# Start-up rework: gain loading, input transposes over two PSUM bank pairs, bias-row DMAs and the early SP queue order

A Trainium2 kernel in raw Bass, reviewed for correctness before it was run.

## The reference

~~~python
import jax, jax.numpy as jnp
from jax import lax
import numpy as np
D_MODEL = 1024
BATCH = 1
SEQ = 1024
DEPTH = 2
N_META = 16
GRID_W = 64
N_MIXERS = 3
RMS_EPS = 1e-6
NA_HEADS = 16
NA_HEAD_DIM = D_MODEL // NA_HEADS
WIN_H = 8
WIN_W = 16
COL_QBLOCK = WIN_W
COL_KBLOCK = 2 * WIN_W
GQA_Q_HEADS = 16
GQA_KV_HEADS = 4
GQA_HEAD_DIM = D_MODEL // GQA_Q_HEADS
Q_BLOCK = 128
ROPE_THETA = 10000.0
ML_HEADS = 4
ML_QK_DIM = D_MODEL // (2 * ML_HEADS)
ML_V_DIM = D_MODEL // ML_HEADS
ML_CHUNK = 64
FFN_RAW = -(-8 * D_MODEL // 3)
FFN_HIDDEN = -(-FFN_RAW // 256) * 256
kernel_name = 'hybrid_natten_gqa_mlstm_encoder'
def rmsnorm(x, g):
    x32 = x.astype(jnp.float32)
    y = x32 * lax.rsqrt(jnp.mean(x32 * x32, axis=-1, keepdims=True) + RMS_EPS)
    return y.astype(x.dtype) * g
def swiglu(h, w1, w3, w2):
    return (jax.nn.silu(h @ w1) * (h @ w3)) @ w2
def neighbourhood_attention(h, w_qkv, rel_bias, meta_bias, w_o):
    b, l, d = h.shape
    t = l - N_META
    rows = t // GRID_W
    wh = min(WIN_H, rows)
    n_cb = GRID_W // COL_QBLOCK
    qkv = (h @ w_qkv).reshape(b, l, 3, NA_HEADS, NA_HEAD_DIM)
    q = qkv[:, :, 0] * (NA_HEAD_DIM ** -0.5)
    k = qkv[:, :, 1]
    v = qkv[:, :, 2]
    qm, km, vm = q[:, :N_META], k[:, :N_META], v[:, :N_META]
    qg = q[:, N_META:].reshape(b, rows, n_cb, COL_QBLOCK, NA_HEADS, NA_HEAD_DIM)
    kg = k[:, N_META:].reshape(b, rows, GRID_W, NA_HEADS, NA_HEAD_DIM)
    vg = v[:, N_META:].reshape(b, rows, GRID_W, NA_HEADS, NA_HEAD_DIM)
    q_cols = np.arange(GRID_W).reshape(n_cb, COL_QBLOCK)
    q_start = np.clip(q_cols - WIN_W // 2, 0, GRID_W - WIN_W)
    k_start = np.clip(np.arange(n_cb) * COL_QBLOCK - WIN_W // 2, 0, GRID_W - COL_KBLOCK)
    k_cols = k_start[:, None] + np.arange(COL_KBLOCK)
    kc = k_cols[:, None, :]
    col_ok = (kc >= q_start[..., None]) & (kc < q_start[..., None] + WIN_W)
    dc_idx = np.clip(kc - q_cols[..., None] + WIN_W - 1, 0, 2 * WIN_W - 2)
    bias_cols = rel_bias.astype(jnp.float32)[:, :, dc_idx]
    mb = meta_bias.astype(jnp.float32)
    def row_attend(args):
        r, q_row = args
        rs = jnp.clip(r - wh // 2, 0, rows - wh)
        k_rows = lax.dynamic_slice_in_dim(kg, rs, wh, axis=1)
        v_rows = lax.dynamic_slice_in_dim(vg, rs, wh, axis=1)
        k_blk = k_rows[:, :, k_cols]
        v_blk = v_rows[:, :, k_cols]
        s = jnp.einsum('bjqhd,bijkhd->bhjqik', q_row, k_blk).astype(jnp.float32)
        dr_idx = rs + jnp.arange(wh) - r + WIN_H - 1
        bias = jnp.transpose(bias_cols[:, dr_idx], (0, 2, 3, 1, 4))
        s = jnp.where(col_ok[:, :, None, :], s + bias[None], -jnp.inf)
        s = s.reshape(b, NA_HEADS, n_cb, COL_QBLOCK, wh * COL_KBLOCK)
        s_meta = jnp.einsum('bjqhd,bmhd->bhjqm', q_row, km).astype(jnp.float32) + mb[None, :, None, None, :]
        p = jax.nn.softmax(jnp.concatenate([s, s_meta], axis=-1), axis=-1).astype(h.dtype)
        p_win = p[..., :wh * COL_KBLOCK].reshape(b, NA_HEADS, n_cb, COL_QBLOCK, wh, COL_KBLOCK)
        p_meta = p[..., wh * COL_KBLOCK:]
        o = jnp.einsum('bhjqik,bijkhd->bjqhd', p_win, v_blk) + jnp.einsum('bhjqm,bmhd->bjqhd', p_meta, vm)
        return o.reshape(b, GRID_W, NA_HEADS * NA_HEAD_DIM)
    out_grid = lax.map(row_attend, (jnp.arange(rows), jnp.moveaxis(qg, 1, 0)))
    out_grid = jnp.moveaxis(out_grid, 0, 1).reshape(b, t, d)
    s_m = jnp.einsum('bqhd,bmhd->bhqm', qm, km).astype(jnp.float32) + mb[None, :, None, :]
    p_m = jax.nn.softmax(s_m, axis=-1).astype(h.dtype)
    out_meta = jnp.einsum('bhqm,bmhd->bqhd', p_m, vm).reshape(b, N_META, d)
    return jnp.concatenate([out_meta, out_grid], axis=1) @ w_o
def axial_rope_tables(l):
    t = l - N_META
    pos = jnp.arange(t, dtype=jnp.int32)
    zeros = jnp.zeros((N_META,), jnp.int32)
    row = jnp.concatenate([zeros, pos // GRID_W]).astype(jnp.float32)
    col = jnp.concatenate([zeros, pos % GRID_W]).astype(jnp.float32)
    sec = GQA_HEAD_DIM // 2
    freqs = 1.0 / (ROPE_THETA ** (jnp.arange(0, sec, 2, dtype=jnp.float32) / sec))
    ang_r = row[:, None] * freqs[None]
    ang_c = col[:, None] * freqs[None]
    return jnp.cos(ang_r), jnp.sin(ang_r), jnp.cos(ang_c), jnp.sin(ang_c)
def rotate_section(x, cos, sin):
    half = x.shape[-1] // 2
    x1, x2 = x[..., :half], x[..., half:]
    cos = cos[None, :, None, :].astype(x.dtype)
    sin = sin[None, :, None, :].astype(x.dtype)
    return jnp.concatenate([x1 * cos - x2 * sin, x2 * cos + x1 * sin], axis=-1)
def apply_axial_rope(x, tables):
    cos_r, sin_r, cos_c, sin_c = tables
    sec = x.shape[-1] // 2
    return jnp.concatenate([rotate_section(x[..., :sec], cos_r, sin_r),
                            rotate_section(x[..., sec:], cos_c, sin_c)], axis=-1)
def gqa_attention(h, w_qkv, q_norm, k_norm, w_o):
    b, l, d = h.shape
    t = l - N_META
    groups = GQA_Q_HEADS // GQA_KV_HEADS
    proj = h @ w_qkv
    nq = GQA_Q_HEADS * GQA_HEAD_DIM
    q = proj[..., :nq].reshape(b, l, GQA_Q_HEADS, GQA_HEAD_DIM)
    kv = proj[..., nq:].reshape(b, l, 2, GQA_KV_HEADS, GQA_HEAD_DIM)
    tables = axial_rope_tables(l)
    q = apply_axial_rope(rmsnorm(q, q_norm), tables) * (GQA_HEAD_DIM ** -0.5)
    k = apply_axial_rope(rmsnorm(kv[:, :, 0], k_norm), tables)
    v = kv[:, :, 1]
    def attend(qb):
        n = qb.shape[1]
        qb = qb.reshape(b, n, GQA_KV_HEADS, groups, GQA_HEAD_DIM)
        s = jnp.einsum('bqkgd,bskd->bkgqs', qb, k).astype(jnp.float32)
        p = jax.nn.softmax(s, axis=-1).astype(h.dtype)
        o = jnp.einsum('bkgqs,bskd->bqkgd', p, v)
        return o.reshape(b, n, GQA_Q_HEADS * GQA_HEAD_DIM)
    out_meta = attend(q[:, :N_META])
    qr = q[:, N_META:].reshape(b, t // Q_BLOCK, Q_BLOCK, GQA_Q_HEADS, GQA_HEAD_DIM)
    out_real = lax.map(attend, jnp.moveaxis(qr, 1, 0))
    out_real = jnp.moveaxis(out_real, 0, 1).reshape(b, t, d)
    return jnp.concatenate([out_meta, out_real], axis=1) @ w_o
def mlstm_scan(q, k, v, log_i, log_f):
    b, n, nh, dk = q.shape
    dv = v.shape[-1]
    nc = n // ML_CHUNK
    def chunk4(a):
        return a.reshape(b, nc, ML_CHUNK, nh, a.shape[-1]).transpose(1, 0, 3, 2, 4)
    def chunk3(a):
        return a.reshape(b, nc, ML_CHUNK, nh).transpose(1, 0, 3, 2)
    tril = jnp.tril(jnp.ones((ML_CHUNK, ML_CHUNK), dtype=bool))
    def step(carry, inp):
        c_mat, n_vec, m = carry
        qc, kc, vc, li, lf = inp
        bcum = jnp.cumsum(lf, axis=-1)
        dmat = jnp.where(tril, bcum[..., :, None] - bcum[..., None, :] + li[..., None, :], -jnp.inf)
        inter = bcum + m[..., None]
        m_t = jnp.maximum(inter, jnp.max(dmat, axis=-1))
        w_intra = jnp.exp(dmat - m_t[..., None])
        w_inter = jnp.exp(inter - m_t)
        s = jnp.einsum('bhtd,bhsd->bhts', qc, kc) * w_intra
        num = jnp.einsum('bhts,bhsv->bhtv', s, vc) + w_inter[..., None] * jnp.einsum('bhvd,bhtd->bhtv', c_mat, qc)
        den = jnp.sum(s, axis=-1) + w_inter * jnp.einsum('bhd,bhtd->bht', n_vec, qc)
        h_out = num / jnp.maximum(jnp.abs(den), jnp.exp(-m_t))[..., None]
        b_last = bcum[..., -1]
        g = b_last[..., None] - bcum + li
        m_new = jnp.maximum(b_last + m, jnp.max(g, axis=-1))
        decay = jnp.exp(b_last + m - m_new)
        wk = jnp.exp(g - m_new[..., None])
        c_new = decay[..., None, None] * c_mat + jnp.einsum('bhs,bhsv,bhsd->bhvd', wk, vc, kc)
        n_new = decay[..., None] * n_vec + jnp.einsum('bhs,bhsd->bhd', wk, kc)
        return (c_new, n_new, m_new), h_out
    init = (jnp.zeros((b, nh, dv, dk), jnp.float32), jnp.zeros((b, nh, dk), jnp.float32),
            jnp.zeros((b, nh), jnp.float32))
    _, hs = lax.scan(step, init, (chunk4(q), chunk4(k), chunk4(v), chunk3(log_i), chunk3(log_f)))
    return hs.transpose(1, 0, 3, 2, 4).reshape(b, n, nh, dv)
def mlstm_mixer(h, w_in, gate_bias, out_norm, w_o):
    b, l, d = h.shape
    f32 = jnp.float32
    nqk = ML_HEADS * ML_QK_DIM
    nv = ML_HEADS * ML_V_DIM
    proj = h @ w_in
    q = proj[..., :nqk].reshape(b, l, ML_HEADS, ML_QK_DIM).astype(f32)
    k = proj[..., nqk:2 * nqk].reshape(b, l, ML_HEADS, ML_QK_DIM).astype(f32) * (ML_QK_DIM ** -0.5)
    v = proj[..., 2 * nqk:2 * nqk + nv].reshape(b, l, ML_HEADS, ML_V_DIM).astype(f32)
    o_pre = proj[..., 2 * nqk + nv:2 * nqk + 2 * nv].astype(f32)
    gates = proj[..., 2 * nqk + 2 * nv:].reshape(b, l, 4, ML_HEADS).astype(f32) + gate_bias.astype(f32)
    log_i_f, log_f_f = gates[:, :, 0], jax.nn.log_sigmoid(gates[:, :, 1])
    log_i_b, log_f_b = gates[:, :, 2], jax.nn.log_sigmoid(gates[:, :, 3])
    pad = ML_CHUNK - N_META
    def pad4(a):
        return jnp.pad(a, ((0, 0), (pad, 0), (0, 0), (0, 0)))
    def pad3(a, val):
        return jnp.pad(a, ((0, 0), (pad, 0), (0, 0)), constant_values=val)
    def flip(a):
        return jnp.flip(a, axis=1)
    qp, kp, vp = pad4(q), pad4(k), pad4(v)
    h_fwd = mlstm_scan(qp, kp, vp, pad3(log_i_f, -jnp.inf), pad3(log_f_f, 0.0))
    h_bwd = flip(mlstm_scan(flip(qp), flip(kp), flip(vp), flip(pad3(log_i_b, -jnp.inf)), flip(pad3(log_f_b, 0.0))))
    h_sum = (h_fwd + h_bwd)[:, pad:]
    h_n = rmsnorm(h_sum, out_norm.reshape(ML_HEADS, ML_V_DIM)).reshape(b, l, nv)
    out = (jax.nn.sigmoid(o_pre) * h_n).astype(h.dtype)
    return out @ w_o
def setup_inputs(seed: int = 0) -> dict:
    key = jax.random.key(seed)
    ks = jax.random.split(key, 24)
    f32 = jnp.float32
    n_a = len(range(0, DEPTH, N_MIXERS))
    n_b = len(range(1, DEPTH, N_MIXERS))
    n_c = len(range(2, DEPTH, N_MIXERS))
    def w(k, shape, fan_in):
        return jax.random.normal(k, shape, f32) * (fan_in ** -0.5)
    def gain(k, shape):
        return 1.0 + 0.05 * jax.random.normal(k, shape, f32)
    gqa_cols = (GQA_Q_HEADS + 2 * GQA_KV_HEADS) * GQA_HEAD_DIM
    ml_cols = 2 * ML_HEADS * ML_QK_DIM + 2 * ML_HEADS * ML_V_DIM + 4 * ML_HEADS
    ib = 0.1 * jax.random.normal(ks[15], (n_c, 2, ML_HEADS), f32)
    fb = jnp.linspace(3.0, 6.0, ML_HEADS, dtype=f32) + 0.1 * jax.random.normal(ks[16], (n_c, 2, ML_HEADS), f32)
    c_gate_bias = jnp.stack([ib[:, 0], fb[:, 0], ib[:, 1], fb[:, 1]], axis=1)
    return {
        'x': jax.random.normal(ks[0], (BATCH, SEQ, D_MODEL), f32),
        'meta_tokens': jax.random.normal(ks[1], (N_META, D_MODEL), f32),
        'norm_mix': gain(ks[2], (DEPTH, D_MODEL)),
        'norm_ffn': gain(ks[3], (DEPTH, D_MODEL)),
        'norm_final': gain(ks[4], (D_MODEL,)),
        'a_w_qkv': w(ks[5], (n_a, D_MODEL, 3 * D_MODEL), D_MODEL),
        'a_rel_bias': 0.5 * jax.random.normal(ks[6], (n_a, NA_HEADS, 2 * WIN_H - 1, 2 * WIN_W - 1), f32),
        'a_meta_bias': 0.1 * jax.random.normal(ks[7], (n_a, NA_HEADS, N_META), f32),
        'a_w_o': w(ks[8], (n_a, D_MODEL, D_MODEL), D_MODEL),
        'b_w_qkv': w(ks[9], (n_b, D_MODEL, gqa_cols), D_MODEL),
        'b_q_norm': gain(ks[10], (n_b, GQA_HEAD_DIM)),
        'b_k_norm': gain(ks[11], (n_b, GQA_HEAD_DIM)),
        'b_w_o': w(ks[12], (n_b, D_MODEL, D_MODEL), D_MODEL),
        'c_w_in': w(ks[13], (n_c, D_MODEL, ml_cols), D_MODEL),
        'c_gate_bias': c_gate_bias,
        'c_out_norm': gain(ks[14], (n_c, ML_HEADS * ML_V_DIM)),
        'c_w_o': w(ks[17], (n_c, ML_HEADS * ML_V_DIM, D_MODEL), ML_HEADS * ML_V_DIM),
        'ffn_w1': w(ks[18], (DEPTH, D_MODEL, FFN_HIDDEN), D_MODEL),
        'ffn_w3': w(ks[19], (DEPTH, D_MODEL, FFN_HIDDEN), D_MODEL),
        'ffn_w2': w(ks[20], (DEPTH, FFN_HIDDEN, D_MODEL), FFN_HIDDEN),
    }
def reference(x, meta_tokens, norm_mix, norm_ffn, norm_final, a_w_qkv, a_rel_bias, a_meta_bias, a_w_o,
              b_w_qkv, b_q_norm, b_k_norm, b_w_o, c_w_in, c_gate_bias, c_out_norm, c_w_o,
              ffn_w1, ffn_w3, ffn_w2):
    b = x.shape[0]
    meta = jnp.broadcast_to(meta_tokens[None].astype(x.dtype), (b, N_META, x.shape[-1]))
    h = jnp.concatenate([meta, x], axis=1)
    for i in range(DEPTH):
        kind, j = i % N_MIXERS, i // N_MIXERS
        u = rmsnorm(h, norm_mix[i])
        if kind == 0:
            mix = neighbourhood_attention(u, a_w_qkv[j], a_rel_bias[j], a_meta_bias[j], a_w_o[j])
        elif kind == 1:
            mix = gqa_attention(u, b_w_qkv[j], b_q_norm[j], b_k_norm[j], b_w_o[j])
        else:
            mix = mlstm_mixer(u, c_w_in[j], c_gate_bias[j], c_out_norm[j], c_w_o[j])
        h = h + mix
        h = h + swiglu(rmsnorm(h, norm_ffn[i]), ffn_w1[i], ffn_w3[i], ffn_w2[i])
    return rmsnorm(h, norm_final)[:, N_META:]
_drawn_inputs = setup_inputs
def setup_inputs(seed=0):
    import zlib
    import numpy as np
    out = dict(_drawn_inputs(seed))
    spreads = {}
    factors = {'norm_mix': 3.271, 'a_meta_bias': 8.0, 'b_q_norm': 8.0, 'b_k_norm': 8.0}
    for name, (base, spread) in spreads.items():
        noise = np.random.default_rng([zlib.crc32(name.encode()), seed]).standard_normal(out[name].shape)
        drawn = base * np.exp(spread * noise) if base else spread * noise
        out[name] = __import__('jax').numpy.asarray(drawn.astype(out[name].dtype))
    for name, factor in factors.items():
        out[name] = (out[name] * factor).astype(out[name].dtype)
    return out
~~~

## The kernel before

This version passed the check below.

Parts that the change does not touch are left out, as marked.

~~~python
from contextlib import ExitStack
import numpy as np
import concourse.bass as bass
from concourse import mybir
from concourse.alu_op_type import AluOpType as ALU
F32 = mybir.dt.float32
F32R = mybir.dt.float32r
BF16 = mybir.dt.bfloat16
ACT = mybir.ActivationFunctionType
AX = mybir.AxisListType
P = 128
D = 1024
KC = D // P
GRID = 1024
META = 16
T = GRID + META
NB = 3
CW = 348
TP = NB * CW
BANKS = [(NB, CW), (2, 512)]
TOK = [TP, GRID]
TW = 9 * P
ROWS, COLS = 16, 64
HR = ROWS // 2
CB = 16
NJ = COLS // CB
WIN_R, WIN_C = 8, 16
WC = 32
K0 = [0, 8, 24, 32]
E0 = [16, 8, 8, 0]
WR = 12
SN = (WR + 1) * WC
KN = (ROWS + 2) * COLS
HD = 64
NH = 16
NPAIR = NH // 2
TILES = 18
VF = 5
FILL_AT = [3, 3, 2] * 3
PV_AT = [2, 5, 7, 8]
HID = 2816
FIT = HID // (2 * P)
EPS = 1e-6
NEG = 1e30
NG = 4
GH = NH // NG
QB = 512
NBP = GH * GRID // (2 * QB)
KT = 9
STEPS = NBP * KT
MT = GH * GRID // P
BT = MT // NBP
QW = GH * GRID
CLEARS = 2 * (4 + -(-QW // (2 * TP))) + 1
GQ_GROUPS = 10 * NG
V_AT = [1, 2, 3]
H_AT = [3, 5, 7, 10, 12, 14, 16, 19, 21, 23]
L_AT = [6, 13, 16, 22, 24]
O_AT = [3, 4]
SUM_AT = 2
ROW_AT = [6, 8]
OR = 5
PB = 6
LAG = 2
PADD = 5
DADD = 3
ARR, EW = 23, 48
# ... lines 68 to 80 left out
def build(nc, A, C, out):
    es = ExitStack()
    with es:
        def sem(name):
            return es.enter_context(nc.semaphore(name))
        def sb(name, shape, dt, stack=None):
            return (stack or es).enter_context(nc.sbuf_tensor(name, shape, dt))
        h_spill = nc.dram_tensor("h_spill", (P, KC, TP), F32, kind="Internal").ap()
        o_spill = nc.dram_tensor("o_spill", (P, KC, TP), F32, kind="Internal").ap()
        qkv_spill = nc.dram_tensor("qkv_spill", (NG, P, 3, TP), F32, kind="Internal").ap()
        bias_rows = nc.dram_tensor("bias_rows", (NH, CB, ARR, EW), F32, kind="Internal").ap()
        PS = es.enter_context(nc.psum_tensor("PS", [P, 8, 512], F32))
        D0, D1 = 0, 3
        OB = (5, 3)
        uh = sb("uh", [P, KC, TP], F32R)
        ul = sb("ul", [P, KC, TP], F32R)
        wraw = sb("wraw", [P, 2, 512], F32)
        wh = sb("wh", [P, 2, 512], F32R)
        wl = sb("wl", [P, 2, 512], F32R)
        rstd = sb("rstd", [P, TP], F32)
        ssq = sb("ssq", [P, TP], F32)
        ident = sb("ident", [P, P], F32)
        ones = sb("ones", [P, P], F32)
        gains = sb("gains", [P, 5, KC], F32)
        ssx = sb("ssx", [P, 9], F32)
        ssv = sb("ssv", [P, 9], F32)
        ssy = sb("ssy", [P, 9], F32)
        sst = sb("sst", [P, 9], F32)
        with ExitStack() as st_h:
            h = sb("h", [P, KC, TP], F32, st_h)
            with ExitStack() as st:
                xt = sb("xt", [P, 9, D], F32, st)
                sq_in = sb("sq_in", [P, 2, TP], F32, st)
            with ExitStack() as st:
                at = sb("at", [P, 2, TP], F32, st)
                gh = sb("gh", [P, 2, 2, TP], F32R, st)
                gl = sb("gl", [P, 2, 2, TP], F32R, st)
                sq_ffn = sb("sq_ffn", [P, 2, TP], F32, st)
                fin = sb("fin", [P, 2, D], F32, st)
            with ExitStack() as st:
# ... lines 121 to 124 left out
        with ExitStack() as st:
# ... lines 126 to 135 left out
            maskb = sb("maskb", [P, 2, NJ, WR * WC], BF16, st)
            mbn = sb("mbn", [P, NH, 2, WC], F32, st)
            mb_raw = sb("mb_raw", [P, NH * META], F32, st)
            vt = sb("vt", [P, TILES, P], F32, st)
            biasb = sb("biasb", [P, 2, 2, 2, WR * EW], F32, st)
        with ExitStack() as st:
            cosb = sb("cosb", [P, TP], F32, st)
# ... lines 143 to 153 left out
            tkv = sb("tkv", [P, TW], F32, st)
            uhf = uh[:, :, :].rearrange("p k t -> p (k t)")
            ulf = ul[:, :, :].rearrange("p k t -> p (k t)")
            qh = [sb("qh0", [P, QW], F32R, st)[:, :], uhf[:, 0:QW]]
            qx = [sb("qx0", [P, QW], F32R, st)[:, :], ulf[:, 0:QW]]
            ks = [sb("ks0", [P, TW], F32R, st)[:, :], uhf[:, QW:QW + TW]]
            kx = [sb("kx0", [P, TW], F32R, st)[:, :], uhf[:, QW + TW:QW + 2 * TW]]
            vg = [sb("vg0", [P, KT, HD], F32, st), sb("vg1", [P, KT, HD], F32, st)]
            pf = sb("pf", [P, PB, 2, QB], F32, st)
            accp = sb("accp", [P, 2, QB], F32, st)
            accd = sb("accd", [P, 2, QB], F32, st)
            nmx = sb("nmx", [P, BT], F32R, st)
            rcp = sb("rcp", [P, QB], F32, st)
            ob2 = sb("ob2", [P, 2, TP], F32, st)
        s_id = sem("ident_loaded")
        s_const = sem("gains_loaded")
        s_raw = [sem("raw_slot0_loaded"), sem("raw_slot1_loaded")]
        s_rawk = [sem("raw_slot0_k_loaded"), sem("raw_slot1_k_loaded")]
        s_whi = sem("weight_hi_made")
        s_wrd = sem("weight_ready")
        s_un = sem("unit_multiplied")
        s_df = sem("group_read")
        s_dv = sem("sum_inverted")
        s_car = sem("tile_waits_over")
        s_sq = sem("square_made")
        s_uh = sem("u_hi_made")
        s_ur = sem("u_ready")
        s_acc = sem("squares_added")
        s_ssq = sem("squares_summed")
        s_st = sem("stat_done")
        s_rt = sem("root_taken")
        s_rs = sem("rstd_ready")
        s_nw = sem("refinement_step")
        s_qsp = [sem(f"qkv_chunk{c}_spilled") for c in range(3)]
        s_qld = sem("qkv_loaded")
        s_vt = sem("gqa_v_transposed")
        s_xl = [sem(f"x_tile{i}_loaded") for i in range(9)]
        s_xt = sem("x_transposed")
        s_xra = sem("x_bank6_read")
        s_xrb = sem("x_bank7_read")
        s_pad = sem("pad_zeroed")
        s_xsq = sem("x_tile_squared")
        s_rv = sem("token_mean_made")
        s_rb = sem("first_rstd_banks_read")
        s_silu = sem("silu_made")
        s_gh = sem("g_hi_made")
        s_gr = sem("g_ready")
        s_hsp = sem("h_spilled")
        s_hld = sem("h_loaded")
        s_osp = sem("o_spilled")
        s_old = [sem(f"o_buffer{i}_loaded") for i in range(OR)]
        s_oh = sem("o_hi_made")
        s_or = sem("o_ready")
        s_fs = sem("final_scaled")
        s_ft = sem("final_transposed")
# ... lines 209 to 211 left out
        U_NA, U_WO, U_FF, U_GQ = 0, [48, 264], [64, 280], 240
        G_NA, G_GQ = 1, 167
        G_WO, G_FF = [25, G_GQ + GQ_GROUPS], [34, G_GQ + GQ_GROUPS + 9]
        G_ST = [0, 33, 166, G_FF[1] - 1, G_FF[1] + 132]
        def kview(ap):
            return ap.rearrange("(k p) c -> p k c", p=P)
        w_qkv, w_qkv_b = kview(A["a_w_qkv"][0]), kview(A["b_w_qkv"][0])
        w_kv = w_qkv_b[:, :, NH * HD:].rearrange("p k (s c) -> p k s c", s=2)
        w_o = [kview(A["a_w_o"][0]), kview(A["b_w_o"][0])]
        w_1 = [kview(A["ffn_w1"][l]) for l in range(2)]
# ... lines 222 to 225 left out
        order = gqa_order()
        s_zero = sem("attention_memory_cleared")
        s_bfill = sem("bias_rows_filled")
        s_brow = sem("bias_rows_written")
        s_bload = [sem("bias_of_even_pair_loaded"), sem("bias_of_odd_pair_loaded")]
        s_na = sem("na_consts_loaded")
# ... lines 232 to 276 left out
        def _(sp):
            def fetch(n, slot, src):
                if not (isinstance(n, int) and n < 2):
                    sp.wait_ge(s_wrd, n - 1)
                if len(src.shape) == 4:
                    dst = wraw[:, slot, :].rearrange("p (k s c) -> p k s c", s=2, c=HD)
                    sp.dma_start(dst[:, :, 0, :], src[:, :, 0, :]).then_inc(s_rawk[slot], 16)
                    sp.dma_start(dst[:, :, 1, :], src[:, :, 1, :]).then_inc(s_raw[slot], 16)
                    return
                dst = wraw[:, slot, 0:src.shape[1] * P].rearrange("p (k c) -> p k c", c=P)
                sp.dma_start(dst, src).then_inc(s_raw[slot], 16)
            def fetch_chunk(n, w, c0):
                for j in range(2):
                    fetch(n + j, j, w[:, 4 * j:4 * j + 4, bass.ds(c0, P)])
            def fetch_up(n, l, it):
                for b in range(2):
                    fetch_chunk(n + 4 * b, w_1[l], 2 * P * it + P * b)
                    fetch_chunk(n + 4 * b + 2, w_3[l], 2 * P * it + P * b)
            def fetch_down(n, l, it):
                for m in range(KC):
                    fetch(n + m, m % 2, w_2[l][:, bass.ds(2 * it, 2), P * m:P * m + P])
            def fetch_ffn(l):
                fetch_up(U_FF[l], l, 0)
                with sp.Fori(0, FIT - 1) as i:
                    fetch_up(16 * i + (U_FF[l] + 8), l, i + 1)
                    fetch_down(16 * i + (U_FF[l] + 16), l, i)
                fetch_down(U_FF[l] + 168, l, FIT - 1)
            def fetch_wo(l, m0=0):
                with sp.Fori(m0, KC) as m:
                    fetch_chunk(2 * m + U_WO[l], w_o[l], P * m)
            def load_bias(p):
                if p < 2:
                    sp.wait_ge(s_brow, 16 * CB)
                else:
                    sp.wait_ge(s_bm, 34 * (p - 1))
                for hd in range(2):
                    for x in range(2):
                        for r in range(HR):
                            a0 = (7 if x else 11) - r
                            sp.dma_start(
                                biasb[CB * r:CB * r + CB, p % 2, hd, x, :].rearrange("p (a e) -> p a e", e=EW),
                                bias_rows[2 * p + hd, :, a0:a0 + WR, :]).then_inc(s_bload[p % 2], 16)
            sp.dma_start(ident[:, :], C["ident"]).then_inc(s_id, 16)
            for i in range(8):
                sp.dma_start(xt[:, i, :],
                             x_g[i % 2, :, CB * (i // 2):CB * (i // 2) + CB, :]).then_inc(s_xl[i], 16)
            sp.dma_start(xt[0:META, 8, :], A["meta_tokens"]).then_inc(s_xl[8], 16)
            fetch_chunk(0, w_qkv, 0)
            sp.wait_ge(s_pad, 3)
            sp.wait_ge(s_xra, 9)
            sp.wait_ge(s_xrb, 9)
            for m in range(KC):
                sp.dma_start(h_spill[:, m, :], h[:, m, :]).then_inc(s_hsp, 16)
            fetch_chunk(2, w_qkv, D)
            load_bias(0)
            load_bias(1)
            fetch_chunk(4, w_qkv, 2 * D)
            fetch_chunk(6, w_qkv, P)
            for p in range(NPAIR - 1):
                fetch_chunk(6 * p + 8, w_qkv, D + P * (p + 1))
                fetch_chunk(6 * p + 10, w_qkv, 2 * D + P * (p + 1))
                if p + 2 < NPAIR:
                    fetch_chunk(6 * p + 12, w_qkv, P * (p + 2))
                    load_bias(p + 2)
            fetch_chunk(U_WO[0], w_o[0], 0)
            fetch_wo(0, 1)
            fetch_ffn(0)
            with sp.Fori(0, NG) as g:
                for c in range(2):
                    fetch_chunk(6 * g + (U_GQ + 2 * c), w_qkv_b, 2 * P * g + P * c)
                for j in range(2):
                    fetch(6 * g + (U_GQ + 4 + j), j, w_kv[:, 4 * j:4 * j + 4, :, bass.ds(HD * g, HD)])
            for m in range(2):
                fetch_chunk(U_WO[1] + 2 * m, w_o[1], P * m)
            for g in range(NG):
                sp.wait_ge(s_gob, 2 * NBP * (g + 1))
                sp.dma_start(o_spill[:, 2 * g:2 * g + 2, :], ob2[:, :, :]).then_inc(s_osp, 16)
            fetch_wo(1, 2)
            fetch_ffn(1)
            for i in range(8):
                sp.wait_ge(s_fca, i + 1)
                sp.wait_ge(s_fcb, i + 1)
                sp.dma_start(out_g[i % 2, :, CB * (i // 2):CB * (i // 2) + CB, :],
                             fin[:, i % 2, :]).then_inc(s_out[i % 2], 16)
            for stored in s_out:
                sp.wait_ge(stored, 16 * 4)
        @block.gpsimd
        def _(po):
# ... lines 365 to 393 left out
            def split_unit(n):
                split(n, n % 2, n // 2 + 1)
            nc.gpsimd.memset(vt[:, :, :], 0.0).then_inc(s_zero, 1)
            po.wait_ge(s_pad, 3)
            for n in range(4):
                split_unit(n)
# ... lines 400 to 402 left out
            for t in (keys[:, :, :], q2[:, :, TP:TW], pb[:, :, :]):
                nc.gpsimd.memset(t, 0.0).then_inc(s_zero, 1)
            nc.gpsimd.memset(mbn[:, :, :, :], NEG).then_inc(s_zero, 1)
            split_unit(4)
            split_unit(5)
            nc.gpsimd.memset(ob[:, :], 0.0).then_inc(s_zero, 1)
            def strips(p):
                po.wait_ge(s_df, 3 * p + (G_NA + 3))
# ... lines 411 to 414 left out
                for j in range(NJ):
                    dst = vt[:, 4 * j:4 * j + 4, :].rearrange("p a (b c) -> p (a b) c", c=WC)
                    for b in range(NJ):
                        lo, hi = max(K0[j], CB * b), min(K0[j] + WC, CB * b + CB)
                        if lo < hi:
                            src = vals[:, 256 * b:256 * b + 256].rearrange("p (r c) -> p r c", c=CB)
                            nc.gpsimd.tensor_copy(dst[:, :, lo - K0[j]:hi - K0[j]],
                                                  src[:, :, lo - CB * b:hi - CB * b]).then_inc(s_vs, 1)
            def tile_bias(p, v, hd):
                n = TILES * p + 2 * v + hd
# ... lines 425 to 444 left out
            for p in range(NPAIR):
                for v in range(9):
# ... lines 447 to 449 left out
                    if p == 0 and v == 0:
                        split_unit(6)
                        po.wait_ge(s_bfill, 16)
                        strips(0)
                    if v in split_at and 6 * (p + 1) + split_at[v] < U_WO[0] + 2:
# ... lines 455 to 509 left out
        def _(pe):
# ... lines 511 to 529 left out
            def dense_of_new_u(n, k, need, l=0):
# ... lines 531 to 535 left out
                else:
                    spread_first()
                unit(n + 1, 1, D0, uhc, ulc, range(4, 8), False, True, l, KC * k)
            def spread(set_, w, x, l=0):
                nb, cw = BANKS[l]
                for c in range(nb):
                    mm = nc.tensor.matmul(PS[:, set_ + c, 0:cw], w, x[:, c * cw:(c + 1) * cw],
                                          start=True, stop=True)
                return mm
            def spread_first():
                pe.wait_ge(s_rs, 1)
                for i in range(9):
                    n = P if i < 8 else TP - GRID
                    mm = nc.tensor.matmul(PS[:, D1 + i // 4, P * (i % 4):P * (i % 4) + n],
                                          ssv[:, i:i + 1].to_broadcast([P, P]), ident[:, 0:n],
                                          start=True, stop=True)
                mm.then_inc(s_st, 1)
            def stat(k):
# ... lines 554 to 556 left out
            def ffn(l):
# ... lines 558 to 565 left out
                def down(n, g, k, par):
                    pe.wait_ge(s_gr, k)
                    xh, xl = [gh[:, par, b, :] for b in range(2)], [gl[:, par, b, :] for b in range(2)]
                    for m in range(KC):
                        pe.wait_ge(s_df, g + (m - 1))
                        unit(n + m, m % 2, D1 if m % 2 else D0, xh, xl, range(2), True, True, l)
                up(ub, gb, 1)
                with pe.Fori(0, FIT // 2) as i:
                    for s in range(2):
                        up(32 * i + (ub + 8 + 16 * s), 24 * i + (gb + 4 + 12 * s))
                        down(32 * i + (ub + 16 + 16 * s), 24 * i + (gb + 8 + 12 * s),
                             4 * i + (2 * FIT * l + 2 * s + 2), s)
                down(ub + 168, gb + 124, 2 * FIT * (l + 1), 0)
            def proj_out(l):
                ohc, olc = [oh[:, k, :] for k in range(KC)], [ol[:, k, :] for k in range(KC)]
                pe.wait_ge(s_df, G_WO[l])
                with pe.Fori(0, KC // 2) as i:
                    for b, set_ in ((0, D0), (1, D1)):
                        n = 4 * i + (U_WO[l] + 2 * b)
                        pe.wait_ge(s_df, 2 * i + (G_WO[l] + b - 1))
                        for j in range(2):
                            pe.wait_ge(s_or, KC * l + 4 * (j + 1))
                            unit(n + j, j, set_, ohc, olc, range(4 * j, 4 * j + 4), j == 0, j == 1, l)
            pe.wait_ge(s_id, 16)
            for i in range(9):
                n = P if i < 8 else META
                pe.wait_ge(s_xl[i], 16)
                for f in range(2):
                    if i:
                        pe.wait_ge(s_xrb if f else s_xra, i)
                    for c in range(4):
                        k = 4 * f + c
                        mm = nc.tensor.transpose(PS[:, 6 + f, c * n:(c + 1) * n],
                                                 xt[0:n, i, k * P:(k + 1) * P], ident[0:n, 0:n])
                    mm.then_inc(s_xt, 1)
            pe.wait_ge(s_pad, 3)
            def filler(n, c, need):
                slot, i = divmod(c, 4)
                if c == 0:
                    pe.wait_ge(s_df, need)
                if i == 0:
                    pe.wait_ge(s_wrd, n + slot + 1)
                a, b = wh[:, slot, P * i:P * i + P], wl[:, slot, P * i:P * i + P]
                for ti, (w, x) in enumerate(((a, uhc), (a, ulc), (b, uhc))):
                    for bk in range(NB):
                        mm = nc.tensor.matmul(PS[:, D0 + bk, 0:CW], w, x[c][:, bk * CW:(bk + 1) * CW],
                                              start=(c == 0 and ti == 0), stop=(c == 7 and ti == 2),
                                              skip_group_check=True)
                if i == 3:
                    mm.then_inc(s_un, 1)
            def scores(p, v):
# ... lines 617 to 621 left out
                for hd in range(2):
# ... lines 623 to 625 left out
                    if v < 8:
                        j, x = v // 2, v % 2
                        mm = nc.tensor.matmul(PS[:, 6 + hd, 0:SN], q, k[:, 5 * x:5 * x + WR + 1, K0[j]:K0[j] + WC],
                                              start=True, stop=True)
                    else:
                        mm = nc.tensor.matmul(PS[:, 6 + hd, 0:WC], q, k[:, 0, 0:WC], start=True, stop=True)
                    mm.then_inc(s_s, 1)
            def probs(p, v, vfills):
                for hd in range(2):
# ... lines 635 to 646 left out
                    else:
                        at_ = [WC, WC + 128, WC + 256, 0]
                    for c, a in enumerate(at_):
                        mm = nc.tensor.transpose(PS[:, 3 + hd, P * c:P * c + P], pb[:, n % 4, a:a + P], ident[:, :])
                    mm.then_inc(s_tf, 1)
            def v_fill(p, f, tiles_done):
# ... lines 653 to 768 left out
            def p_sums(n):
                pe.wait_ge(s_dacc, DADD * (n + 1))
                pe.wait_ge(s_mset, 2 * min(n + 2, NBP * NG))
                for e in range(2):
                    nc.tensor.matmul(PS[64 * e:64 * e + 64, 4, :], ones[:, 0:HD], accd[:, e, :],
                                     start=True, stop=True).then_inc(s_sum, 1)
            def v_by_key(g, f):
                pe.wait_ge(s_qld, 48 * g + 48)
# ... lines 777 to 795 left out
            def p_v(s):
# ... lines 797 to 801 left out
                for e in range(2):
                    nc.tensor.matmul(PS[64 * e:64 * e + 64, OB[n % 2], :], vg[par][:, kt, :],
                                     pf[:, s % PB, e, :], start=(kt == 0), stop=(kt == KT - 1),
                                     skip_group_check=True).then_inc(s_gpv, 1)
            for f in range(3):
                v_by_key(0, f)
# ... lines 808 to 851 left out
            for i in range(8):
                pe.wait_ge(s_fs, KC * (i // 4 + 1))
                for f in range(2):
                    if i:
                        pe.wait_ge(s_fcb if f else s_fca, i)
                    for c in range(4):
                        mm = nc.tensor.transpose(PS[:, 6 + f, P * c:P * c + P],
                                                 h[:, 4 * f + c, P * i:P * i + P], ident[:, :])
                    mm.then_inc(s_ft, 1)
        @block.scalar
        def _(act):
            def squares(k, m, buf, sem_, need):
# ... lines 864 to 868 left out
                if k < 4:
                    nc.scalar.activation(uh[:, m, 0:t], h[:, m, 0:t], ACT.Copy,
                                         scale=gains[:, k, m:m + 1]).then_inc(s_uh, 1)
            def root(k):
                act.wait_ge(s_df, G_ST[k] + 1)
                t = TOK[k // 3]
                nc.scalar.activation(ssq[:, 0:t], rstd[:, 0:t], ACT.Sqrt).then_inc(s_rt, 1)
            def ffn(l):
                gb = G_FF[l]
                def up(g, par):
                    for b in range(2):
                        act.wait_ge(s_df, g + (2 * b + 1))
                        nc.scalar.activation(at[:, b, 0:TOK[l]], at[:, b, 0:TOK[l]], ACT.Silu).then_inc(s_silu, 1)
                        act.wait_ge(s_df, g + (2 * b + 2))
                        nc.scalar.activation(gh[:, par, b, 0:TOK[l]], at[:, b, 0:TOK[l]], ACT.Copy).then_inc(s_gh, 1)
                up(gb, 0)
                with act.Fori(0, FIT // 2) as i:
# ... lines 886 to 892 left out
            def proj_out(l):
                act.wait_ge(s_osp, 16 * (KC + NG * l))
                for m in range(OR):
                    act.dma_start(oraw[:, m, :], o_spill[:, m, :]).then_inc(s_old[m], 16)
                for m in range(KC):
                    act.dma_start(h[:, m, :], h_spill[:, m, :]).then_inc(s_hld, 16)
                for m in range(KC):
                    turns = 2 if m % OR < KC - OR else 1
                    act.wait_ge(s_old[m % OR], 16 * (turns * l + m // OR + 1))
                    nc.scalar.activation(oh[:, m, 0:TOK[l]], oraw[:, m % OR, 0:TOK[l]], ACT.Copy).then_inc(s_oh, 1)
                    if 0 <= m - 1 < KC - OR:
                        act.wait_ge(s_or, KC * l + m)
                        act.dma_start(oraw[:, m - 1, :], o_spill[:, m - 1 + OR, :]).then_inc(s_old[m - 1], 16)
                for m in range(KC):
                    squares(2 * l + 1, m, sq_wo, s_df, G_WO[l] + m + 1)
                root(2 * l + 1)
            act.dma_start(gains[:, 0, :], A["norm_mix"][0].rearrange("(k p) -> p k", p=P),
                          allow_slow_non_contiguous=True).then_inc(s_const, 16)
            act.dma_start(gains[:, 1, :], A["norm_ffn"][0].rearrange("(k p) -> p k", p=P),
                          allow_slow_non_contiguous=True).then_inc(s_const, 16)
            act.dma_start(gains[:, 2, :], A["norm_mix"][1].rearrange("(k p) -> p k", p=P),
                          allow_slow_non_contiguous=True).then_inc(s_const, 16)
            act.dma_start(gains[:, 3, :], A["norm_ffn"][1].rearrange("(k p) -> p k", p=P),
                          allow_slow_non_contiguous=True).then_inc(s_const, 16)
            act.dma_start(gains[:, 4, :], A["norm_final"].rearrange("(k p) -> p k", p=P),
                          allow_slow_non_contiguous=True).then_inc(s_const, 16)
            def rel_bias(c):
                act.dma_start(bias_rows[:, c, 4:19, c + 1:c + 32], A["a_rel_bias"][0],
                              allow_slow_non_contiguous=True).then_inc(s_brow, 16)
            for i in range(9):
                n = P if i < 8 else META
                act.wait_ge(s_xt, 2 * i + 2)
                nc.scalar.activation(h[:, 4:8, P * i:P * i + n],
                                     PS[:, 7, 0:4 * n].rearrange("p (c n) -> p c n", n=n),
                                     ACT.Copy).then_inc(s_xrb, 1)
                if i == 0:
                    act.wait_ge(s_pad, 3)
                if i >= 2:
                    act.wait_ge(s_xsq, i - 1)
                act.wait_ge(s_xl[i], 16)
                nc.scalar.activation(sq_in[0:n, i % 2, 0:D], xt[0:n, i, :], ACT.Square,
                                     accum_out=ssx[0:n, i:i + 1]).then_inc(s_xsq, 1)
                if i == 0:
                    act.wait_ge(s_zero, 1)
                    act.dma_start(bias_rows.rearrange("h c a e -> (h c a e)").rearrange("(p n) -> p n", p=P),
                                  vt[:, :, :].rearrange("p a b -> p (a b)")[:, 0:NH * CB * ARR * EW // P]
                                  ).then_inc(s_bfill, 16)
                if i == 3:
                    act.wait_ge(s_bfill, 16)
                if 3 <= i <= 6:
                    for c in range(4 * (i - 3), 4 * (i - 2)):
                        rel_bias(c)
            act.wait_ge(s_const, 80)
            act.wait_ge(s_xra, 9)
            act.wait_ge(s_xrb, 9)
            def u_hi(m):
                nc.scalar.activation(uh[:, m, :], h[:, m, :], ACT.Copy,
                                     scale=gains[:, 0, m:m + 1]).then_inc(s_uh, 1)
            for m in range(4):
                u_hi(m)
            act.wait_ge(s_rv, 1)
            nc.scalar.activation(ssy[:, :], ssv[:, :], ACT.Sqrt).then_inc(s_rt, 1)
            for m in range(4, KC):
                u_hi(m)
            act.wait_ge(s_ur, KC)
            act.wait_ge(s_hsp, 16 * KC)
            act.dma_start(maskb[:, :, :, :], C["mask"]).then_inc(s_na, 16)
            act.dma_start(mb_raw[:, :], A["a_meta_bias"].rearrange("a h m -> a (h m)")
                          .partition_broadcast(P)).then_inc(s_na, 16)
            act.wait_ge(s_zero, 5)
            def key_order(p):
                act.wait_ge(s_df, 3 * p + (G_NA + 2))
                if p >= 2:
                    act.wait_ge(s_s, TILES * (p - 1))
                kp = keys[:, p % 2, :]
                grid = kp[:, COLS:COLS + GRID].rearrange("p (r j c) -> p r j c", j=NJ, c=CB)
                nc.scalar.activation(grid, ssq[:, 0:GRID].rearrange("p (j r c) -> p r j c", j=NJ, c=CB),
                                     ACT.Copy).then_inc(s_kn, 1)
                for row in (0, ROWS + 1):
                    for c0 in (8, 32):
                        nc.scalar.activation(kp[:, COLS * row + c0:COLS * row + c0 + META],
                                             ssq[:, GRID:T], ACT.Copy).then_inc(s_kn, 1)
            def exp(p, v, hd):
                n = TILES * p + 2 * v + hd
# ... lines 977 to 981 left out
            def t_copy(p, v, hd):
                n = TILES * p + 2 * v + hd
                act.wait_ge(s_tf, n + 1)
                if v == 8:
                    act.wait_ge(s_pv, 5 * p)
                    nc.scalar.activation(pm[:, hd, :], PS[:, 3 + hd, 0:P], ACT.Copy).then_inc(s_th, 1)
                    return
                j, x = v // 2, v % 2
# ... lines 990 to 993 left out
                nc.scalar.activation(pt[:, j % 2, hd, :, P * x:P * x + P],
                                     PS[:, 3 + hd, :].rearrange("p (c n) -> p c n", n=P), ACT.Copy).then_inc(s_th, 1)
            def o_copy(p, i):
                act.wait_ge(s_pv, 5 * p + (2, 4, 5)[i])
                if i == 0 and p:
                    act.wait_ge(s_osp, 16 * p)
                n = 512 if i < 2 else META
                nc.scalar.activation(ob[:, 512 * i:512 * i + n], PS[:, 5, 0:n], ACT.Copy).then_inc(s_ob, 1)
            def o_spilled(p):
                act.wait_ge(s_ob, 3 * p + 3)
                act.dma_start(o_spill[:, p, :], ob[:, :]).then_inc(s_osp, 16)
            def v_copy3(p, f):
# ... lines 1006 to 1008 left out
                nc.scalar.activation(vx[:, 4 * f:4 * f + n, :], PS[:, 3, 0:P * n].rearrange("p (t d) -> p t d", t=n),
                                     ACT.Copy).then_inc(s_vca, 1)
            key_order(0)
            act.wait_ge(s_zero, 6)
            for p in range(NPAIR):
                for v in range(9):
# ... lines 1015 to 1070 left out
            def set_max(n, e):
# ... lines 1072 to 1074 left out
                act.wait_ge(s_mrow, 2 * n + e + 1)
                nc.scalar.activation(qx[g % 2][64:65, q0:q0 + QB], PS[64:65, 4, :], ACT.Copy).then_inc(s_mset, 1)
            def hi_part(g, par, n):
                if n == 0:
                    act.wait_ge(s_qld, 48 * g + 48)
                    nc.scalar.activation(ks[par][0:64, 0:TP], tkv[0:64, 0:TP], ACT.Copy).then_inc(s_gqh, 1)
                elif n == 1:
                    nc.scalar.activation(kx[par][0:64, 0:T], tkv[0:64, 0:T], ACT.Copy).then_inc(s_gs1, 1)
                else:
                    hh, half = divmod(n - 2, 2)
                    c, e = divmod(hh, 2)
                    q = slice(64 * half, 64 * half + 64)
                    nc.scalar.activation(qh[par][q, GRID * hh:GRID * hh + GRID], tqb[64 * e:64 * e + 64, c, 0:GRID],
                                         ACT.Copy).then_inc(s_gs1 if half == 0 else s_gqh, 1)
            def v_copy(g, par, f):
                act.wait_ge(s_vt, 3 * g + f + 1)
                n = min(4, KT - 4 * f)
                nc.scalar.activation(vg[par][:, 4 * f:4 * f + n, :],
                                     PS[:, 4, 0:P * n].rearrange("p (t d) -> p t d", t=n)[:, :, HD:P],
                                     ACT.Copy).then_inc(s_vgh, 1)
            def exp(s, e):
                kt = s % KT
# ... lines 1097 to 1134 left out
            for i in range(8):
                act.wait_ge(s_ft, 2 * i + 1)
                if i >= 2:
                    act.wait_ge(s_out[i % 2], 16 * (i // 2))
                nc.scalar.activation(fin[:, i % 2, 0:512], PS[:, 6, :], ACT.Copy).then_inc(s_fca, 1)
        @block.vector
        def _(dve):
# ... lines 1142 to 1217 left out
            def proj_out(l):
                for m in range(KC):
                    dve.wait_ge(s_oh, KC * l + m + 1)
                    tok = slice(0, TOK[l])
                    nc.vector.tensor_tensor(ol[:, m, tok], oraw[:, m % OR, tok], oh[:, m, tok].bitcast(F32),
                                            ALU.subtract).then_inc(s_or, 1)
                dve.wait_ge(s_hld, 16 * KC * (l + 1))
                for m in range(KC):
                    add_to_h(m, D1 if m % 2 else D0, s_un, U_WO[l] + 2 * m + 2, l)
                    if m:
                        add_square(2 * l + 1, m - 1, sq_wo)
                add_square(2 * l + 1, KC - 1, sq_wo)
                rsqrt(2 * l + 1, sq_wo)
            nc.vector.memset(ones[:, :], 1.0).then_inc(s_pad, 1)
            nc.vector.memset(h[:, :, T:TP], 0.0).then_inc(s_pad, 1)
            nc.vector.memset(ssx[:, :], 1.0).then_inc(s_pad, 1)
            for i in range(9):
                n = P if i < 8 else META
                dve.wait_ge(s_xt, 2 * i + 1)
                nc.vector.tensor_copy(h[:, 0:4, P * i:P * i + n],
                                      PS[:, 6, 0:4 * n].rearrange("p (c n) -> p c n", n=n)).then_inc(s_xra, 1)
            dve.wait_ge(s_xsq, 9)
            nc.vector.tensor_scalar(ssv[:, :], ssx[:, :], 1.0 / D, EPS, ALU.mult, ALU.add).then_inc(s_rv, 1)
            dve.wait_ge(s_const, 80)
            dve.wait_ge(s_pad, 3)
            dve.wait_ge(s_xra, 9)
            def u_lo(m):
                dve.wait_ge(s_uh, m + 1)
                nc.vector.scalar_tensor_tensor(ul[:, m, :], h[:, m, :], gains[:, 0, m:m + 1],
                                               uh[:, m, :].bitcast(F32), op0=ALU.mult,
                                               op1=ALU.subtract).then_inc(s_ur, 1)
            for m in range(4):
                u_lo(m)
            dve.wait_ge(s_rt, 1)
            refine(ssv[:, :], ssy[:, :], sst[:, :], 0).then_inc(s_rs, 1)
            for m in range(4, KC):
                u_lo(m)
            dve.wait_ge(s_st, 1)
            nc.vector.tensor_copy(rstd[:, 0:GRID].rearrange("p (b c) -> p b c", b=2),
# ... lines 1257 to 1302 left out
            take_q(0)
            dve.wait_ge(s_zero, 5)
            dve.wait_ge(s_na, 32)
            for cls, at_ in ((0, 8), (1, 0)):
# ... lines 1307 to 1368 left out
            for par in range(2):
                clear = [ks[par][:, TP:TW], kx[par][0:64, T:TW], kx[par][64:P, :]]
                clear += [qx[par][64:P, a:min(a + 2 * TP, QW)] for a in range(0, QW, 2 * TP)]
                for t in clear:
                    base = 0 if t.shape[0] == P or t.shape[1] < TP and t.shape[0] == 64 else 64
                    nc.vector.tensor_copy(t, zero[base:base + t.shape[0], 0:t.shape[1]]).then_inc(s_gz, 1)
            nc.vector.tensor_copy(ident_r[:, :], ident[:, :]).then_inc(s_gz, 1)
            dve.wait_ge(s_gz, CLEARS - 2)
            for par in range(2):
                nc.vector.tensor_scalar(kx[par][64:65, 0:T], zero[64:65, 0:T], 1.0, None,
                                        ALU.add).then_inc(s_gz, 1)
            def take_max(n, i, set_=0):
# ... lines 1381 to 1383 left out
                nc.vector.tensor_reduce(nmx[:, i:i + 1], PS[:, set_:set_ + 3, 0:CW], AX.XY, ALU.max,
                                        negate=True).then_inc(s_mr, 1)
            def lo_part(part):
                dve.wait_ge(s_gqh, part + 1)
# ... lines 1388 to 1496 left out
_INS = ["x", "meta_tokens", "norm_mix", "norm_ffn", "norm_final", "a_w_qkv", "a_rel_bias", "a_meta_bias",
        "a_w_o", "b_w_qkv", "b_q_norm", "b_k_norm", "b_w_o", "ffn_w1", "ffn_w3", "ffn_w2"]
def kernel(**inputs):
# ... lines 1500 to 1503 left out
    for name in _INS:
        a = np.ascontiguousarray(inputs[name])
        arrays[f"in_{name}"] = a
        given[name] = nc.dram_tensor(f"in_{name}", a.shape, mybir.dt.from_np(a.dtype), kind="ExternalInput").ap()
    for name, a in tables().items():
        arrays[f"table_{name}"] = a
        consts[name] = nc.dram_tensor(f"table_{name}", a.shape, mybir.dt.from_np(a.dtype), kind="ExternalInput").ap()
    out = nc.dram_tensor("out_0", (1, GRID, D), F32, kind="ExternalOutput").ap()
# ... lines 1512 to 1514 left out
~~~

## The change

The change shortens the kernel's start. The five gain vectors are loaded as contiguous 128-element rows into `graw` and turned by one PE transpose into the `gains` layout, in place of five element-strided DMAs. The input transposes alternate between banks 6/7 and 4/5, so PE can fill one pair while VectorE drains the other with a single copy, and ScalarE keeps only the squares. The relative-bias scatter moves from the ScalarE queue to SP, and the second weight chunk is fetched before the `h` spill.

~~~diff
--- before.py
+++ after.py
@@ -37,8 +37,9 @@
 TILES = 18
 VF = 5
 FILL_AT = [3, 3, 2] * 3
 PV_AT = [2, 5, 7, 8]
+X_BANK = [6, 4]
 HID = 2816
 FIT = HID // (2 * P)
 EPS = 1e-6
 NEG = 1e30
@@ -101,8 +102,9 @@
         ssq = sb("ssq", [P, TP], F32)
         ident = sb("ident", [P, P], F32)
         ones = sb("ones", [P, P], F32)
         gains = sb("gains", [P, 5, KC], F32)
+        graw = sb("graw", [5 * KC, P], F32)
         ssx = sb("ssx", [P, 9], F32)
         ssv = sb("ssv", [P, 9], F32)
         ssy = sb("ssy", [P, 9], F32)
         sst = sb("sst", [P, 9], F32)
@@ -165,9 +167,11 @@
             nmx = sb("nmx", [P, BT], F32R, st)
             rcp = sb("rcp", [P, QB], F32, st)
             ob2 = sb("ob2", [P, 2, TP], F32, st)
         s_id = sem("ident_loaded")
-        s_const = sem("gains_loaded")
+        s_graw = sem("gain_rows_loaded")
+        s_gt = sem("gains_transposed")
+        s_const = sem("gains_ready")
         s_raw = [sem("raw_slot0_loaded"), sem("raw_slot1_loaded")]
         s_rawk = [sem("raw_slot0_k_loaded"), sem("raw_slot1_k_loaded")]
         s_whi = sem("weight_hi_made")
         s_wrd = sem("weight_ready")
@@ -189,9 +193,8 @@
         s_vt = sem("gqa_v_transposed")
         s_xl = [sem(f"x_tile{i}_loaded") for i in range(9)]
         s_xt = sem("x_transposed")
         s_xra = sem("x_bank6_read")
-        s_xrb = sem("x_bank7_read")
         s_pad = sem("pad_zeroed")
         s_xsq = sem("x_tile_squared")
         s_rv = sem("token_mean_made")
         s_rb = sem("first_rstd_banks_read")
@@ -321,18 +324,21 @@
                 sp.dma_start(xt[:, i, :],
                              x_g[i % 2, :, CB * (i // 2):CB * (i // 2) + CB, :]).then_inc(s_xl[i], 16)
             sp.dma_start(xt[0:META, 8, :], A["meta_tokens"]).then_inc(s_xl[8], 16)
             fetch_chunk(0, w_qkv, 0)
+            sp.wait_ge(s_bfill, 16)
+            for c in range(CB):
+                sp.dma_start(bias_rows[:, c, 4:19, c + 1:c + 32], A["a_rel_bias"][0],
+                             allow_slow_non_contiguous=True).then_inc(s_brow, 16)
+            fetch_chunk(2, w_qkv, D)
             sp.wait_ge(s_pad, 3)
             sp.wait_ge(s_xra, 9)
-            sp.wait_ge(s_xrb, 9)
             for m in range(KC):
                 sp.dma_start(h_spill[:, m, :], h[:, m, :]).then_inc(s_hsp, 16)
-            fetch_chunk(2, w_qkv, D)
             load_bias(0)
-            load_bias(1)
             fetch_chunk(4, w_qkv, 2 * D)
             fetch_chunk(6, w_qkv, P)
+            load_bias(1)
             for p in range(NPAIR - 1):
                 fetch_chunk(6 * p + 8, w_qkv, D + P * (p + 1))
                 fetch_chunk(6 * p + 10, w_qkv, 2 * D + P * (p + 1))
                 if p + 2 < NPAIR:
@@ -586,19 +592,21 @@
                         for j in range(2):
                             pe.wait_ge(s_or, KC * l + 4 * (j + 1))
                             unit(n + j, j, set_, ohc, olc, range(4 * j, 4 * j + 4), j == 0, j == 1, l)
             pe.wait_ge(s_id, 16)
+            pe.wait_ge(s_graw, 80)
+            nc.tensor.transpose(PS[:, 0, 0:5 * KC], graw[:, :], ident[0:5 * KC, 0:5 * KC]).then_inc(s_gt, 1)
             for i in range(9):
                 n = P if i < 8 else META
                 pe.wait_ge(s_xl[i], 16)
-                for f in range(2):
-                    if i:
-                        pe.wait_ge(s_xrb if f else s_xra, i)
-                    for c in range(4):
-                        k = 4 * f + c
-                        mm = nc.tensor.transpose(PS[:, 6 + f, c * n:(c + 1) * n],
-                                                 xt[0:n, i, k * P:(k + 1) * P], ident[0:n, 0:n])
-                    mm.then_inc(s_xt, 1)
+                if i >= 2:
+                    pe.wait_ge(s_xra, i - 1)
+                for k in range(KC):
+                    mm = nc.tensor.transpose(PS[:, X_BANK[i % 2] + k // 4, k % 4 * n:(k % 4 + 1) * n],
+                                             xt[0:n, i, k * P:(k + 1) * P], ident[0:n, 0:n])
+                mm.then_inc(s_xt, 1)
+            pe.wait_ge(s_const, 1)
+            pe.wait_ge(s_xra, 9)
             pe.wait_ge(s_pad, 3)
             def filler(n, c, need):
                 slot, i = divmod(c, 4)
                 if c == 0:
@@ -905,47 +913,25 @@
                         act.dma_start(oraw[:, m - 1, :], o_spill[:, m - 1 + OR, :]).then_inc(s_old[m - 1], 16)
                 for m in range(KC):
                     squares(2 * l + 1, m, sq_wo, s_df, G_WO[l] + m + 1)
                 root(2 * l + 1)
-            act.dma_start(gains[:, 0, :], A["norm_mix"][0].rearrange("(k p) -> p k", p=P),
-                          allow_slow_non_contiguous=True).then_inc(s_const, 16)
-            act.dma_start(gains[:, 1, :], A["norm_ffn"][0].rearrange("(k p) -> p k", p=P),
-                          allow_slow_non_contiguous=True).then_inc(s_const, 16)
-            act.dma_start(gains[:, 2, :], A["norm_mix"][1].rearrange("(k p) -> p k", p=P),
-                          allow_slow_non_contiguous=True).then_inc(s_const, 16)
-            act.dma_start(gains[:, 3, :], A["norm_ffn"][1].rearrange("(k p) -> p k", p=P),
-                          allow_slow_non_contiguous=True).then_inc(s_const, 16)
-            act.dma_start(gains[:, 4, :], A["norm_final"].rearrange("(k p) -> p k", p=P),
-                          allow_slow_non_contiguous=True).then_inc(s_const, 16)
-            def rel_bias(c):
-                act.dma_start(bias_rows[:, c, 4:19, c + 1:c + 32], A["a_rel_bias"][0],
-                              allow_slow_non_contiguous=True).then_inc(s_brow, 16)
+            for i, gain in enumerate((A["norm_mix"][0], A["norm_ffn"][0], A["norm_mix"][1], A["norm_ffn"][1],
+                                      A["norm_final"])):
+                act.dma_start(graw[KC * i:KC * i + KC, :], gain.rearrange("(k p) -> k p", p=P)).then_inc(s_graw, 16)
+            act.wait_ge(s_zero, 1)
+            act.dma_start(bias_rows.rearrange("h c a e -> (h c a e)").rearrange("(p n) -> p n", p=P),
+                          vt[:, :, :].rearrange("p a b -> p (a b)")[:, 0:NH * CB * ARR * EW // P]
+                          ).then_inc(s_bfill, 16)
+            act.wait_ge(s_pad, 3)
             for i in range(9):
                 n = P if i < 8 else META
-                act.wait_ge(s_xt, 2 * i + 2)
-                nc.scalar.activation(h[:, 4:8, P * i:P * i + n],
-                                     PS[:, 7, 0:4 * n].rearrange("p (c n) -> p c n", n=n),
-                                     ACT.Copy).then_inc(s_xrb, 1)
-                if i == 0:
-                    act.wait_ge(s_pad, 3)
                 if i >= 2:
                     act.wait_ge(s_xsq, i - 1)
                 act.wait_ge(s_xl[i], 16)
                 nc.scalar.activation(sq_in[0:n, i % 2, 0:D], xt[0:n, i, :], ACT.Square,
                                      accum_out=ssx[0:n, i:i + 1]).then_inc(s_xsq, 1)
-                if i == 0:
-                    act.wait_ge(s_zero, 1)
-                    act.dma_start(bias_rows.rearrange("h c a e -> (h c a e)").rearrange("(p n) -> p n", p=P),
-                                  vt[:, :, :].rearrange("p a b -> p (a b)")[:, 0:NH * CB * ARR * EW // P]
-                                  ).then_inc(s_bfill, 16)
-                if i == 3:
-                    act.wait_ge(s_bfill, 16)
-                if 3 <= i <= 6:
-                    for c in range(4 * (i - 3), 4 * (i - 2)):
-                        rel_bias(c)
-            act.wait_ge(s_const, 80)
+            act.wait_ge(s_const, 1)
             act.wait_ge(s_xra, 9)
-            act.wait_ge(s_xrb, 9)
             def u_hi(m):
                 nc.scalar.activation(uh[:, m, :], h[:, m, :], ACT.Copy,
                                      scale=gains[:, 0, m:m + 1]).then_inc(s_uh, 1)
             for m in range(4):
@@ -1230,16 +1216,19 @@
                 rsqrt(2 * l + 1, sq_wo)
             nc.vector.memset(ones[:, :], 1.0).then_inc(s_pad, 1)
             nc.vector.memset(h[:, :, T:TP], 0.0).then_inc(s_pad, 1)
             nc.vector.memset(ssx[:, :], 1.0).then_inc(s_pad, 1)
+            dve.wait_ge(s_gt, 1)
+            nc.vector.tensor_copy(gains[:, :, :].rearrange("p g k -> p (g k)"), PS[:, 0, 0:5 * KC]).then_inc(s_const, 1)
             for i in range(9):
                 n = P if i < 8 else META
-                dve.wait_ge(s_xt, 2 * i + 1)
-                nc.vector.tensor_copy(h[:, 0:4, P * i:P * i + n],
-                                      PS[:, 6, 0:4 * n].rearrange("p (c n) -> p c n", n=n)).then_inc(s_xra, 1)
+                dve.wait_ge(s_xt, i + 1)
+                nc.vector.tensor_copy(h[:, :, P * i:P * i + n].rearrange("p (b c) n -> p b c n", b=2),
+                                      PS[:, X_BANK[i % 2]:X_BANK[i % 2] + 2, 0:4 * n]
+                                      .rearrange("p b (c n) -> p b c n", n=n)).then_inc(s_xra, 1)
             dve.wait_ge(s_xsq, 9)
             nc.vector.tensor_scalar(ssv[:, :], ssx[:, :], 1.0 / D, EPS, ALU.mult, ALU.add).then_inc(s_rv, 1)
-            dve.wait_ge(s_const, 80)
+            dve.wait_ge(s_const, 1)
             dve.wait_ge(s_pad, 3)
             dve.wait_ge(s_xra, 9)
             def u_lo(m):
                 dve.wait_ge(s_uh, m + 1)
~~~

## The check

The check is the build for the chip, then a run in the instruction-level simulator with its race detector on. The run must end, and the outputs must be finite and agree with the reference within bounds. The ways it can end:

A. it passes
B. a data race: two accesses to the same memory (SBUF, PSUM or DRAM) that nothing orders, a PSUM bank conflict among them
C. a semaphore race: a wait that different increments can meet, or an increment or clear that is not ordered with a wait and can change what the wait sees
D. deadlock or hang: instructions wait on each other for ever, whether the build finds the cycle, the simulator stops, or the run times out
E. NaN or inf turns up in an output or on the way
F. wrong values: finite, but they differ from the reference by more than the check allows
G. a read of memory that was never written or still holds another tile's data, or an access out of bounds
H. the build refuses the kernel: no space, an operand or instruction that the hardware rules do not allow, or a check of the builder such as low-precision accumulation
I. the chip stops the program with an error

## The review, before the run

**Gains.** Five DMAs each add 16 to `s_graw`, and PE waits for the full 80, so no partial count can satisfy the wait. The DMA page of the Trainium skill warns about partial counts on a shared semaphore.
- `graw` row 8i+k holds elements 128k..128k+127 of gain i. The transpose puts that in PSUM column 8i+k, which matches the flattened `p (g k)` view of `gains`.
- The operands are [40,128] with a 40×40 identity, the same form as the existing 16-row meta transpose.
- All 40 rows are written before the read, and `ident` is covered by `s_id`.
- VectorE reads bank 0 after `s_gt`. PE returns to bank 0 only after `pe.wait_ge(s_const, 1)`.
- ScalarE and VectorE both wait for `s_const` at 1 before they use `gains`.

**Transpose banks.** Tiles 0, 2, 4, 6, 8 use banks 6/7 and tiles 1, 3, 5, 7 use banks 4/5.
- Tile i reuses the pair of tile i-2, and `pe.wait_ge(s_xra, i - 1)` means copies 0..i-2 are done. Tile 2 needs 1 and tile 8 needs 7. Both are right.
- While PE fills one pair, VectorE reads the other, so there is no same-bank overlap of the kind the PSUM page forbids.
- `s_xt` now rises once per tile, on the eighth transpose, and VectorE waits for `i + 1`.
- Banks 4/5 also belong to set D1=3, which `spread_first` writes. `pe.wait_ge(s_xra, 9)` precedes that.

**Copy shape.** Both sides are [128,2,4,n], with k = 4b+c on each. For tile 8, n=16 and columns 1024..1039 are filled. The pad from T to TP is zeroed under `s_pad`. A PSUM read across several banks has precedent in `take_max`.

**Readers of `h`.** VectorE now writes all of it. SP's spill, ScalarE's `u_hi` and VectorE's `u_lo` all wait for `s_xra` at 9. Dropping `s_xrb` loses no order, because ScalarE no longer writes `h`.

**Squares.** `s_pad` at 3 covers the `ssx` memset. `s_xsq` at i-1 protects the two `sq_in` slots. `s_xsq` at 9 precedes the mean.

**Bias rows.** The `vt` memset is GpSimd's first operation and gives `s_zero` 1. The fill DMA then gives `s_bfill` 16.
- SP waits for that before issuing its 16 scatters. They add 256, equal to the `16 * CB` that `load_bias` awaits.
- `strips(0)` still waits for `s_bfill` before it overwrites `vt`.

**Memory under `biasb`.** `load_bias(0)` used to be held back by scatters issued late in ScalarE's tile loop, and that delay is gone.
- `vt` is cleared with no wait while `xt` is loading, so it must lie above `h`, `xt` and `sq_in`.
- `biasb` is allocated after `vt`, so it should lie higher still and overlay nothing live.

**SP order.** `fetch_chunk(2)` needs `s_wrd` at 1 and 2. Those are the splits of units 0 and 1, which need only loaded weights and `s_pad`.
- `load_bias(1)` now follows `fetch_chunk(6)`, which needs `s_wrd` at 5 and 6. Splits 4 and 5 come before the pair loop and use no bias.
- Pair 1's bias is first needed at v=8 of p=0, after those splits, so no cycle appears. The `s_bload` counts stay at 512 per pair.

**Engine cycles.** VectorE does the pad memsets before waiting for `s_gt`. That wait depends only on `ident` and the gain rows. ScalarE's squares depend only on loads, pads and GpSimd's `vt` memset, which waits for nothing.

**Numerics.** The gains take the same fp32 transpose path as `x`, so the results should not move.

**Least trust.** `graw` adds 512 bytes per partition for the whole kernel. The `h` and output-projection phase and the grouped-attention phase are both large, and parts of their allocations are not shown. A leftover wait for the old totals (`s_const` 80, `s_xt` 18) in a part not shown would hang, but every visible use has been updated.

A 84%, B 4%, C 1%, D 4%, E 1%, F 1%, G 1%, H 4%, I 0%

Forecast: A

## The result

The version passed the check. It also gave the right result on a Trainium2 chip.

## Which parts matter

Each of these was run through the same check:

- the change without its part at lines 193 to 335 (from `s_xrb = sem("x_bank7_read")`) of the kernel before: deadlocked ("DeadlockException: Deadlock detected! / simulate(): machine quiescent with 5 timeline(s) still parked — deadlock: /   core 0 I-12848: parked on SemWait { wait: SyncWait { sync_type: semaphore, id: 147, ant_name: Some("h_spilled"), wait_mode: sem_ge_imm, wait_value: Some(128), wait_reg: None }, receive_overhead_ns: 4 }")

## Why

The version passes because, as far as the printed lines show, each dropped wait either lost its purpose or has a replacement that counts the new events.

**Two bank pairs for the transposes.** Tiles alternate between banks 6/7 and 4/5 through `X_BANK[i % 2]`.
- PE returns to a pair two tiles later, and `pe.wait_ge(s_xra, i - 1)` demands that copies 0 to i-2 are done. Tile 2 needs count 1 and tile 8 needs count 7.
- VectorE waits with `dve.wait_ge(s_xt, i + 1)`, and `s_xt` rises once per tile, on the eighth transpose.
- A wait for `i - 2` would let PE write a pair that VectorE may still be reading (not run).

**Bank 0 for the gains.** PE transposes into bank 0 after `pe.wait_ge(s_graw, 80)`, which is five DMAs of 16.
- VectorE copies after `s_gt` and raises `s_const` once. PE waits for that count before later work in D0.
- The old total of 80 on `s_const` had to become 1 on both readers. Either one left at 80 would never be met (not run).

**The layout of `gains`.** Row `KC * i + k` of `graw` becomes PSUM column 8i+k. The flattened `p (g k)` view has the same order, so each gain lands in its old place.

**The SP queue.** This is the place that a run decides. The scatters moved from ScalarE to SP, and SP's wait for `s_xrb` went away together with ScalarE's copies that raised it.
- With the part at lines 193 to 335 left out, SP again holds `sp.wait_ge(s_xrb, 9)` ahead of the `h_spill` DMAs. ScalarE no longer contains any `.then_inc(s_xrb, 1)`.
- On ScalarE, `act.wait_ge(s_hsp, 16 * KC)` stands after the `u_hi` work and after `act.wait_ge(s_ur, KC)`. It needs 128 from SP's spill.
- So ScalarE waits for the spill, and SP stops before the spill on a count that no printed line raises. The message shows a timeline parked on "h_spilled" with value 128, which agrees.
- The message does not name the engine, and ScalarE's is the only printed wait on `s_hsp`. If the timeline is ScalarE's, it had passed `act.wait_ge(s_ur, KC)`, so the new gains, transposes and squares had run that far.
- The same variant issues no scatter on either queue, so `sp.wait_ge(s_brow, 16 * CB)` would have been the next obstacle. That follows from the code; the run stopped earlier.

**The bias rows in DRAM.** The zero fill comes first, then SP's `sp.wait_ge(s_bfill, 16)`, then 16 scatters that raise `s_brow` to 256. `load_bias` waits for exactly that. `strips(0)` overwrites `vt` only after `po.wait_ge(s_bfill, 16)`.

**The new order of fetches.** `fetch_chunk(2, ...)` waits for `s_wrd` at 1 and 2, and GpSimd makes those splits from units 0 and 1, fetched earlier. Moving `load_bias(1)` behind `fetch_chunk(6, ...)` adds waits only for splits that precede the pair loop.

**What stays open.** The old wait for `s_xrb` also held `load_bias(0)` behind most of ScalarE's squares. That hold is gone. It is harmless if `biasb` shares no bytes with `xt` or `sq_in`. The pass with the race detector on supports this, but the printed allocations do not prove it. No timing is shown, so the speed gain is not settled either.

## On a chip

The version also gave the right result on a Trainium2 chip, so the outcome there is not open for that run. The check's race detector also looks for two engines in one PSUM bank with nothing to order them; the Trainium skill's page "PSUM — Partial Sum Buffer" says the hardware does not arbitrate such overlaps in one bank and quadrant but raises an error and can return wrong data. One right run does not show every interleaving.

## The review in hindsight

The forecast of A was right. The deciding steps were the counts: `s_xra` at `i - 1` against two bank pairs, `s_const` at 1 on every visible reader, and 16 scatters giving 256 on `s_brow`. It also followed the SP reordering through `s_wrd` and found no cycle, in the area where the run with a part left out deadlocked.

One step was too broad: "Dropping `s_xrb` loses no order, because ScalarE no longer writes `h`." That holds for `h`. In the kernel before, though, ScalarE's ninth `s_xrb` increment came after its squares of tiles 0 to 7, so SP's wait also kept `load_bias(0)` behind those. The review traced the lost delay only to the late scatters. Its check on the memory under `biasb` covered the same danger, but it rested on allocation order with "should lie higher still", not on a line that orders the accesses.

## What to carry to other kernels

When a change deletes a producer, find every wait on its semaphore in every engine's stream and move them in the same edit: here, leaving SP's old block in place ended in a deadlock that showed up on another engine, at `h_spilled`. When a wait is removed, list everything that engine had done before the increment, not only the access the semaphore was named for. When one buffer pair becomes two, recount the reuse wait with the first and last trips written out.
